# A change to a kernel

A Trainium2 kernel in Tile for eight cores. Each change is traced through the code before it is run; then its result is given, and at the end why.

## The inputs

From the reference program:

~~~python
D_MODEL = 2048
BATCH = 1
SEQ = 256
DEPTH = 2
HEAD_DIM = 128
N_Q_HEADS = 12
N_KV_HEADS = 4
GROUP = N_Q_HEADS // N_KV_HEADS
N_MEM_HEADS = 4
MEM_LEN = 256
WINDOW = 128
SW_BLOCK = 128
MOBA_BLOCK = 256
MOBA_TOPK = 3
MOBA_Q_CHUNK = 16
D_FF = 4 * D_MODEL
N_A_LAYERS = DEPTH // 2
N_B_LAYERS = DEPTH - N_A_LAYERS
ALPHA = (2 * DEPTH) ** 0.25
BETA = (8 * DEPTH) ** -0.25
LN_EPS = 1e-5
NEG_INF = -1e30
Q_W = N_Q_HEADS * HEAD_DIM
KV_W = N_KV_HEADS * HEAD_DIM
MQ_W = N_MEM_HEADS * HEAD_DIM
MIX_W = Q_W + MQ_W
IN_A_W = Q_W + 2 * KV_W + MQ_W
kernel_name = "yoco_swa_sink_moba_memory_deepnorm"
_drawn_inputs = setup_float32
def setup_float32(seed: int = 0) -> dict:
    key = jax.random.key(0)
    ks = jax.random.split(key, 12)
    nrm = jax.random.normal
    s = D_MODEL ** -0.5
    x = nrm(ks[0], (BATCH, SEQ, D_MODEL), jnp.float32)
    mem = nrm(ks[1], (BATCH, MEM_LEN, D_MODEL), jnp.float32)
    col_a = jnp.concatenate([jnp.ones((Q_W + KV_W,)), jnp.full((KV_W,), BETA),
                             jnp.ones((MQ_W,))]).astype(jnp.float32)
    w_in_a = nrm(ks[2], (N_A_LAYERS, D_MODEL, IN_A_W), jnp.float32) * s * col_a
    sinks_a = nrm(ks[3], (N_A_LAYERS, N_Q_HEADS), jnp.float32) * 0.5
    w_q_b = nrm(ks[4], (N_B_LAYERS, D_MODEL, MIX_W), jnp.float32) * s
    col_kv = jnp.concatenate([jnp.ones((KV_W,)), jnp.full((KV_W,), BETA)]).astype(jnp.float32)
    w_kv_shared = nrm(ks[5], (D_MODEL, 2 * KV_W), jnp.float32) * s * col_kv
    col_m = jnp.concatenate([jnp.ones((MQ_W,)), jnp.full((MQ_W,), BETA)]).astype(jnp.float32)
    w_mem_kv = nrm(ks[6], (DEPTH, D_MODEL, 2 * MQ_W), jnp.float32) * s * col_m
    w_o = nrm(ks[7], (DEPTH, MIX_W, D_MODEL), jnp.float32) * (MIX_W ** -0.5) * BETA
    w_up = nrm(ks[8], (DEPTH, D_MODEL, D_FF), jnp.float32) * s
    w_down = nrm(ks[9], (DEPTH, D_FF, D_MODEL), jnp.float32) * (D_FF ** -0.5) * BETA
    ln_g = 1.0 + 0.02 * nrm(ks[10], (DEPTH, 2, D_MODEL), jnp.float32)
    ln_b = 0.02 * nrm(ks[11], (DEPTH, 2, D_MODEL), jnp.float32)
    return {"x": x, "mem": mem, "w_in_a": w_in_a, "sinks_a": sinks_a, "w_q_b": w_q_b,
            "w_kv_shared": w_kv_shared, "w_mem_kv": w_mem_kv, "w_o": w_o,
            "w_up": w_up, "w_down": w_down, "ln_g": ln_g, "ln_b": ln_b}
def setup_float32(seed=0):
    import zlib
    import numpy as np
    out = dict(_drawn_inputs(seed))
    spreads = {}
    factors = {'mem': 4.319, 'sinks_a': 8.0, 'w_mem_kv': 3.655}
    for name, (base, spread) in spreads.items():
        noise = np.random.default_rng([zlib.crc32(name.encode()), seed]).standard_normal(out[name].shape)
        drawn = base * np.exp(spread * noise) if base else spread * noise
        out[name] = __import__('jax').numpy.asarray(drawn.astype(out[name].dtype))
    for name, factor in factors.items():
        out[name] = (out[name] * factor).astype(out[name].dtype)
    return out
def setup_inputs():
    return {k: jnp.asarray(v).astype(jnp.bfloat16) for k, v in setup_float32(0).items()}
~~~

## The kernel

This version passes the check below.

~~~python
import numpy as np
import ml_dtypes
import concourse.bass as bass
from concourse import mybir
BF = mybir.dt.bfloat16
F32 = mybir.dt.float32
ALU = mybir.AluOpType
ACTF = mybir.ActivationFunctionType
ALPHA = 4.0 ** 0.25
EPS = 1e-5
SCALE = 128.0 ** -0.5
GROUPS = [list(range(8))]
DEPTH_Q = 3
PE_TREE = ((0, 0), (1, 1), (2, 0), (3, 1))
KORD = list(range(0, 16, 2)) + list(range(1, 16, 2))
def input_shard_spec():
    c = ("core_a", "core_b", "hbm")
    return {
        "mem": (None, None, c),
        "w_mem_kv": (None, None, ("hbm", "core_a", "core_b")),
        "w_up": (None, None, c),
        "w_down": (None, c, None),
    }
def _tables():
    slopes = (2.0 ** (-8.0 * np.arange(1, 13) / 12.0)).astype(np.float32)
    per = np.zeros((8, 128, 6), np.float32)
    sel = np.zeros((8, 13, 2), np.float32)
    for r in range(8):
        p, par = r // 2, r % 2
        ha = 3 * p + par
        pair = [slopes[ha], slopes[3 * p + 2] if par else np.float32(0.0)]
        for i in range(2):
            hi = pair[i].astype(ml_dtypes.bfloat16).astype(np.float32)
            per[r, :, 2 * i] = -hi
            per[r, :, 2 * i + 1] = -(pair[i] - hi)
        per[r, :, 4] = par
        per[r, :, 5] = 1.0 - par
        sel[r, ha, 0] = -1.0
        sel[r, 3 * p + 2 if par else 12, 1] = -1.0
    return per, sel.astype(ml_dtypes.bfloat16)
def kernel(tc, ins, outs):
    nc = tc.nc
    V, S, T, SP, G = nc.vector, nc.scalar, nc.tensor, nc.sync, nc.gpsimd
    per_np, sel_np = _tables()
    per_d = nc.inline_tensor(per_np, name="tab_per")
    sel_d = nc.inline_tensor(sel_np, name="tab_sel")
    x = ins["x"]
    with (
        tc.sbuf_pool(name="w", bufs=1) as wp,
        tc.sbuf_pool(name="act", bufs=1) as ap,
        tc.sbuf_pool(name="wk", bufs=2) as wk,
        tc.psum_pool(name="ps", bufs=1) as ps,
    ):
        paced = []
        depth_q = [DEPTH_Q]
        def dma(out, in_, cost=1):
            ins_ = SP.dma_start(out=out, in_=in_)
            paced.append(ins_)
            depth = depth_q[0]
            if len(paced) > depth:
                tc.add_manual_dep(
                    ins_.ins,
                    paced[-1 - depth].ins.name,
                    mybir.DependencyInfo(mybir.DependencyClass.Sync, mybir.DependencyReason.DATA),
                    reason="bound the queue ahead of exchanges",
                )
            return ins_
        def load(shape, dt, src, name, pool=ap, eng=SP):
            t = pool.tile(shape, dt, name=name)
            eng.dma_start(out=t[:], in_=src)
            return t
        memn = ap.tile([128, 2, 256], BF, name="memn", tag="hx_m")
        ident_t = ap.tile([128, 128], BF, name="ident")
        ident = ident_t[:]
        xn = [wk.tile([128, 2048], BF, name="y") for b in range(2)]
        xd = []
        def load_x(eng, b):
            for c in range(2):
                xd.append(
                    eng.dma_start(
                        out=xn[b][:, 1024 * c : 1024 * c + 1024],
                        in_=x[0, 128 * b : 128 * b + 128, 1024 * c : 1024 * c + 1024],
                    )
                )
        SP.dma_start(out=memn[:], in_=ins["mem"][0].rearrange("(h t) c -> t h c", t=128))
        load_x(S, 0)
        load_x(S, 1)
        wm = []
        def load_mem(l):
            m_ = wp.tile([128, 16, 128], BF, name=f"wm{l}")
            for k in range(2):
                dma(
                    m_[:, 8 * k : 8 * k + 8, :],
                    ins["w_mem_kv"][l].rearrange("(j k) c -> j k c", k=16)[:, 8 * k : 8 * k + 8, :],
                )
            wm.append(m_)
        load_mem(0)
        pid = SP.partition_id()
        par = pid % 2
        pr = pid // 2
        prs = {"T": None, "S": None, "V": None}
        for e, eng in (("T", T), ("S", S), ("V", V)):
            prs[e] = eng.snap(eng.partition_id() // 2).with_bounds(min_val=0, max_val=3)
        ha = SP.snap(3 * pr + par).with_bounds(min_val=0, max_val=11)
        gb_t = ap.tile([32, 512], BF, name="gb_in")
        G.dma_start(out=gb_t[:, 0:256], in_=ins["ln_g"].rearrange("l i (f n) -> (l i f) n", n=256))
        G.dma_start(out=gb_t[:, 256:512], in_=ins["ln_b"].rearrange("l i (f n) -> (l i f) n", n=256))
        S.preload_act_table_set("natural_log_exp_and_others")
        cb = ap.tile([128, 4, 128], BF, name="cb")
        dtab = [cb[:, 2:4, :], cb[:, 1:3, :], cb[:, 0:3:2, :]]
        gsel = []
        grp = ap.tile([16, 128], F32, name="grp")
        bm = ap.tile([128, 128], F32, name="bm")
        def affine(out, pattern, op, fill, base=0, mult=1):
            G.affine_select(
                out=out, in_=out, pattern=pattern, compare_op=op, fill=fill, base=base, channel_multiplier=mult
            )
        G.memset(ident, 0.0)
        affine(ident, [[-1, 128]], ALU.not_equal, 1.0)
        G.memset(grp[:], 0.0)
        affine(grp[:], [[0, 8], [-1, 16]], ALU.not_equal, 1.0)
        def dist_tables():
            neg = -1e33
            for n, base in ((0, -128), (1, -128), (2, 0)):
                t = cb[:, n, :]
                G.iota(t, [[1, 128]], base=base, channel_multiplier=-1, allow_small_or_imprecise_dtypes=True)
            affine(cb[:, 1, :], [[1, 128]], ALU.is_gt, neg, 0, -1)
            affine(cb[:, 2, :], [[-1, 128]], ALU.is_ge, neg)
            G.memset(cb[:, 3, :], neg)
            g_ = ap.tile([32, 4, 128], BF, name="gsel", tag="hx_m")
            G.memset(g_[:], 1.0)
            affine(g_[:], [[128, 4], [1, 128]], ALU.is_ge, 0.0, 0, -16)
            affine(g_[:], [[-128, 4], [-1, 128]], ALU.is_ge, 0.0, 15, 16)
            gsel.append(g_)
        S.preload_act_table_set("natural_log_exp_and_others")
        def load_cols(tile_ap, src2d, off, parts):
            n = 16 // parts
            for k in range(parts):
                dma(
                    tile_ap[:, n * k : n * k + n, :],
                    src2d[128 * n * k : 128 * n * (k + 1), bass.ds(off, 128)].rearrange("(k j) c -> j k c", j=128),
                )
        WA = ins["w_in_a"][0]
        QB = ins["w_q_b"][0]
        KVB = ins["w_kv_shared"]
        offb_a = SP.snap(2560 + 128 * pr - par * (2304 - 256 * pr)).with_bounds(min_val=256, max_val=2944)
        offb_b = SP.snap(1536 + 128 * pr - par * (1280 - 256 * pr)).with_bounds(min_val=256, max_val=1920)
        kvo = SP.snap(128 * pr + 512 * par).with_bounds(min_val=0, max_val=896)
        wq, wkv, wo = [], [], []
        wup, wdn = [], []
        def load_kv(l):
            kv_ = wp.tile([128, 16, 128], BF, name=f"wkv{l}", tag="wkv")
            load_cols(kv_, WA if l == 0 else KVB, kvo + 1536 if l == 0 else kvo, 2 + 2 * l)
            wkv.append(kv_)
        def load_q(l, i):
            q_ = wp.tile([128, 16, 128], BF, name=f"wq{l}{i}", tag=f"wq{i}")
            qs, ob = (WA, offb_a) if l == 0 else (QB, offb_b)
            load_cols(q_, qs, ob if i else 128 * ha, 2 + 2 * l)
            if i == 0:
                wq.append([])
            wq[l].append(q_)
        def load_wo(l):
            o_ = [wp.tile([128, 2048], BF, name=f"wo{l}{i}", tag=f"wo{i}") for i in range(2)]
            for i, off in enumerate((128 * ha, offb_b)):
                for c in range(2):
                    cs = slice(1024 * c, 1024 * c + 1024)
                    dma(o_[i][:, cs], ins["w_o"][l][bass.ds(off, 128), cs])
            wo.append(o_)
        def load_up(l):
            u_ = []
            for c in range(4):
                halves = []
                for hf in range(2):
                    t = wp.tile([128, 8, 256], BF, name=f"wu{l}{c}{hf}", tag=f"wu{c}{hf}")
                    for k in range(2):
                        r0 = 1024 * hf + 512 * k
                        dma(
                            t[:, 4 * k : 4 * k + 4, :],
                            ins["w_up"][l, r0 : r0 + 512, 256 * c : 256 * c + 256].rearrange("(k j) c -> j k c", j=128),
                        )
                    halves.append(t)
                u_.append(halves)
            wup.append(u_)
        def load_down(l):
            d_ = []
            for n in range(4):
                halves = []
                for hf in range(2):
                    t = wp.tile([128, 4, 512], BF, name=f"wd{l}{n}{hf}", tag=f"wd{n}{hf}")
                    for k in range(2):
                        r0 = 512 * hf + 256 * k
                        dma(
                            t[:, 2 * k : 2 * k + 2, :],
                            ins["w_down"][l, r0 : r0 + 256, 512 * n : 512 * n + 512].rearrange(
                                "(k j) c -> j k c", j=128
                            ),
                        )
                    halves.append(t)
                d_.append(halves)
            wdn.append(d_)
        per = load([128, 6], F32, per_d[bass.ds(pid, 1), :, :].rearrange("o p c -> (o p) c"), "per")
        sel = load([13, 2], BF, sel_d[bass.ds(pid, 1), :, :].rearrange("o p c -> (o p) c"), "sel")
        sk = ap.tile([13, 1], BF, name="sk")
        V.memset(sk[:], -1e30)
        SP.dma_start(out=sk[0:12, :], in_=ins["sinks_a"].rearrange("o h -> h o"))
        load_kv(0)
        depth_q[0] = 5
        load_q(0, 0)
        depth_q[0] = DEPTH_Q
        load_q(0, 1)
        load_wo(0)
        xtok = x[0].rearrange("t (f n) -> t f n", n=256)
        hown = [
            load([128, 256], BF, xtok[bass.ds(16 * pid + 128 * b, 16), :, :].rearrange("t f n -> f t n"), f"hx{b}")
            for b in range(2)
        ]
        load_up(0)
        depth_q[0] = 4
        load_down(0)
        depth_q[0] = DEPTH_Q
        load_mem(1)
        load_kv(1)
        load_q(1, 0)
        load_q(1, 1)
        load_wo(1)
        load_up(1)
        load_down(1)
        def bank(tag, n, shape, dt=F32):
            return ps.tile(shape, dt, tag=tag, name=tag, bufs=n)
        ev, od = per[:, 4:5], per[:, 5:6]
        recv = [[ap.tile([128, 8, 256], BF, name=f"recv{i}{b}")[:] for b in range(2)] for i in range(2)]
        gath1 = ap.tile([128, 2, 2048], BF, name="gath1")
        gath0 = ap.tile([128, 2, 2048], BF, name="gath0")
        gath = [[g_[:, b, :] for b in range(2)] for g_ in (gath0, gath1)]
        xt = gath1[:].rearrange("p b (k t) -> p (b k) t", t=256)
        memt = ap.tile([128, 16, 256], BF, name="memt")
        rmv = [ap.tile([128, 8, 256], BF, name=f"rmv{l}") for l in range(2)]
        warm = ap.tile([128, 512], BF, name="warm")
        V.memset(warm[:], 0.0)
        rkv = [ap.tile([128, 8, 128], BF, name=f"rkv{b}") for b in range(2)]
        bufs = recv[0] + recv[1] + [gath0[:], gath1[:], memt[:], rmv[0][:], rmv[1][:], rkv[0][:], rkv[1][:]]
        with tc.collective(replica_groups=GROUPS, shared_outs=bufs, sems=30) as cc:
            sems = list(cc.sems)
            def gather(dst, src, how="R p e -> S p R e", sizes=None):
                s = sems.pop(0)
                inc = cc.remote_dma_broadcast_einops(dst, src, remote_sem=s, repeat=how, sizes=sizes)
                cc.wait_inc(s, inc, acquire=[dst])
            def scatter_chunk(dst, y, n, s):
                return cc.remote_dma_broadcast_einops(
                    dst[32 * n : 32 * n + 32],
                    y[:, 512 * n : 512 * n + 512],
                    remote_sem=s,
                    rearrange="R (S t) (f n) -> S (f t) R n",
                    sizes=dict(t=16, f=2),
                )
            ev_t = {}
            clock = [0.0]
            def sig(name, delay=0.0):
                ev_t[name] = clock[0] + delay
            def keep_warm(gap):
                bk = bank("acc", 2, [128, 512])
                for _ in range(int(gap / 0.28)):
                    T.matmul(bk[:], lhsT=warm[:, 0:128], rhs=warm[:], start=True, stop=True)
            def run(streams):
                live = [[g, 0.0, None, 0] for g in streams]
                while live:
                    best = None
                    for n, st in enumerate(live):
                        at = st[1]
                        if st[2] is not None:
                            if st[2] not in ev_t:
                                continue
                            at = max(at, ev_t[st[2]])
                        key = (max(at, clock[0]), st[3], n)
                        if best is None or key < best[0]:
                            best = (key, st)
                    (at, _, _), st = best
                    if at - clock[0] > 0.6:
                        keep_warm(at - clock[0] - 0.4)
                    clock[0] = at
                    try:
                        cost, delay, wait, low = next(st[0])
                    except StopIteration:
                        live.remove(st)
                        continue
                    clock[0] += cost
                    st[1:] = [clock[0] + delay, wait, low]
            locked, locked_a = [False], [False]
            def take():
                while locked[0]:
                    yield go(0, 0.1)
                locked[0] = True
            def go(cost=0.0, delay=0.0, wait=None, low=0):
                return cost, delay, wait, low
            slo = ap.tile([128, 2, 2, 128], BF, name="slo")
            def slopes_in():
                for i in range(2):
                    for j in range(2):
                        V.tensor_scalar(slo[:, i, j, :], ident, per[:, 2 * i + j : 2 * i + j + 1], None, ALU.mult)
            def gains_in():
                yield go(0, 0, "y00", 1)
                pb = bank("m", 2, [128, 512])
                T.matmul(pb[:, 0:128], lhsT=grp[:], rhs=grp[:], start=True, stop=True)
                S.activation(bm[:], pb[:, 0:128], ACTF.Copy, scale=1.0 / 2048.0)
                yield go(0.2, 0, None, 1)
                for i in range(4):
                    pg = bank("m", 2, [128, 512])
                    T.matmul(pg[:], lhsT=gsel[0][:, i, :], rhs=gb_t[:], start=True, stop=True)
                    (V.tensor_copy if i % 2 else S.copy)(gb[:, i].rearrange("p a n -> p (a n)"), pg[:])
                    yield go(0.3, 0, None, 0)
            gb = ap.tile([128, 4, 2, 256], BF, name="gb")
            mt = ap.tile([128, 2, 256], BF, name="mt")
            ktb = [ap.tile([128, 2, 128], F32, name=f"ktb{l}") for l in range(2)]
            vb = [ap.tile([128, 2, 128], BF, name=f"vb{l}") for l in range(2)]
            kta = [ap.tile([128, 2, 128], BF, name=f"kta{l}") for l in range(2)]
            va = [ap.tile([128, 2, 128], BF, name=f"va{l}") for l in range(2)]
            for l in range(2):
                G.memset(kta[l][:, 1, :], 0.0)
                G.memset(va[l][:, 1, :], 0.0)
            def x_transpose(b, q):
                pt = bank("acc", 2, [128, 4, 128], BF)
                for i in range(4):
                    kb = 4 * q + i
                    T.transpose(pt[:, i, :], xn[b][:, 128 * kb : 128 * kb + 128], ident)
                dst = xt[:, 4 * q : 4 * q + 4, 128 * b : 128 * b + 128]
                if q % 2:
                    S.copy(dst, pt[:])
                else:
                    V.tensor_copy(dst, pt[:])
            def mem_transpose():
                dst = memt[:].rearrange("p (kk c) t -> p kk c t", c=2)
                for c in range(2):
                    pt = bank("m", 2, [128, 2, 128], BF)
                    for h in range(2):
                        T.transpose(pt[:, h, :], memn[:, h, c::2], ident)
                    S.copy(mt[:, c, :], pt[:].rearrange("p h t -> p (h t)"))
                    gather(dst[:, :, c, :], mt[:, c, :], "R (jj kk) t -> S (R jj) kk t", dict(jj=16, kk=8))
            def ht_view(ap_):
                v = ap_.rearrange("p (c r f t) -> p c f r t", c=2, f=8, r=8)
                return lambda kb: v[:, kb % 2, kb // 2]
            def pick(eng, t, i):
                return t[:, bass.ds(2 * prs[eng] + i, 1), :].rearrange("p o t -> p (o t)")
            def mem_kv(l):
                pk = bank("m", 2, [128, 512])
                for kb in KORD:
                    T.matmul(
                        pk[:, 0:256],
                        lhsT=wm[l][:, kb, :],
                        rhs=memt[:, kb, :],
                        start=kb == KORD[0],
                        stop=kb == KORD[-1],
                    )
                    if kb in (6, 14, 7, 15):
                        yield go(0.5)
                mk = wk.tile([128, 256], BF, name="mk", bufs=1)
                S.copy(mk[:], pk[:, 0:256])
                if l:
                    yield go(0, 0, "r10")
                gather(rmv[l][:], mk[:])
                V.tensor_scalar(ktb[l][:].rearrange("p h t -> p (h t)"), pk[:, 0:256], od, None, ALU.mult)
            def mem_v(l):
                pv = bank("m", 2, [128, 2, 128], BF)
                for h in range(2):
                    T.transpose(pv[:, h, :], pick("T", rmv[l], 1)[:, 128 * h : 128 * h + 128], ident)
                if l:
                    V.tensor_scalar(vb[l][:], pv[:], od, None, ALU.mult)
                else:
                    V.scalar_tensor_tensor(vb[l][:], pv[:], od, vb[l][:], ALU.mult, ALU.add)
                sig(f"mem{l}", 0.5)
            def kv_proj(l, ht, n, cost):
                pk = bank("m", 2, [128, 512])
                ko = KORD if l else range(16)
                for kb in ko:
                    T.matmul(pk[:, 0:n], lhsT=wkv[l][:, kb, :], rhs=ht(kb), start=kb == ko[0], stop=kb == ko[-1])
                yield go(cost)
                kv = wk.tile([128, 256], BF, name="kv", bufs=1)
                S.copy(kv[:, 0:n], pk[:, 0:n])
                return kv
            def q_proj(l, ht, n, i, cost, mid=None, tag="acc"):
                pq = bank(tag, 2, [128, 512])
                ko = KORD if l else range(16)
                for kb in ko:
                    T.matmul(pq[:, 0:n], lhsT=wq[l][i][:, kb, :], rhs=ht(kb), start=kb == ko[0], stop=kb == ko[-1])
                    if mid and kb == 7:
                        yield go(cost / 2)
                        mid()
                        cost = cost / 2
                yield go(cost)
                q = wk.tile([128, 256], F32 if i else BF, name=f"q{i}")
                S.activation(q[:, 0:n], pq[:, 0:n], ACTF.Copy, scale=-SCALE)
                return q
            def kv_in(l, b):
                pv = bank("m", 2, [128, 128], BF)
                T.transpose(pv[:], pick("T", rkv[b], 1), ident)
                (V.tensor_copy if l else S.copy)(kta[l][:, b, :], pick("V" if l else "S", rkv[b], 0))
                V.scalar_tensor_tensor(ktb[l][:, b, :], pick("V", rkv[b], 0), ev, ktb[l][:, b, :], ALU.mult, ALU.add)
                S.copy(va[l][:, b, :], pv[:])
                if l:
                    V.scalar_tensor_tensor(vb[l][:, b, :], pv[:], ev, vb[l][:, b, :], ALU.mult, ALU.add)
                else:
                    V.tensor_scalar(vb[l][:, b, :], pv[:], ev, None, ALU.mult)
            def bias(l, b):
                tab = dtab[0] if b == 0 else dtab[1 + l]
                pls = []
                for i in range(2):
                    pl = bank("up" if l == 0 and b else "lg", 2, [128, 512])
                    for j in range(2):
                        T.matmul(pl[:, 0:256], lhsT=slo[:, i, j, :], rhs=tab, start=j == 0, stop=False)
                    if l == 0:
                        T.matmul(
                            pl[:, 256:257],
                            lhsT=sk[:].to_broadcast([13, 128]),
                            rhs=sel[:, i : i + 1],
                            start=False,
                            stop=False,
                        )
                    pls.append(pl)
                return pls
            def attn(l, b, qt, q0, pls):
                n = 257 if l == 0 else 256
                kt, vv = (kta[l], ktb[l]), (va[l], vb[l])
                nm = wk.tile([128, 2], F32, name="nm")
                den = wk.tile([128, 2], F32, name="den")
                pe = wk.tile([128, 2, 257], F32, name="pe")
                pn = wk.tile([128, 2, 256], BF, name="pn")
                for i in range(2):
                    T.matmul(
                        pls[i][:, 0:256],
                        lhsT=qt[i][:, q0 : q0 + 128],
                        rhs=kt[i][:].rearrange("p h t -> p (h t)"),
                        start=False,
                        stop=True,
                    )
                for i in range(2):
                    V.tensor_reduce(nm[:, i : i + 1], pls[i][:, 0:n], axis=mybir.AxisListType.X, op=ALU.min)
                    S.activation(
                        pe[:, i, 0:n],
                        pls[i][:, 0:n],
                        ACTF.Exp,
                        bias=nm[:, i : i + 1],
                        scale=-1.0,
                        accum_out=den[:, i : i + 1],
                    )
                yield go(1.1 if l == 0 else 0.7, 1.2)
                for i in range(2):
                    V.reciprocal(den[:, i : i + 1], den[:, i : i + 1])
                    V.tensor_scalar(pn[:, i, :], pe[:, i, 0:256], den[:, i : i + 1], None, ALU.mult)
                yield go(0, 0.9)
                if l:
                    locked_a[0] = False
                pt = bank("m", 2, [128, 4, 128], BF)
                pts = wk.tile([128, 4, 128], BF, name="pts")
                for i in range(2):
                    for h in range(2):
                        T.transpose(pt[:, 2 * i + h, :], pn[:, i, 128 * h : 128 * h + 128], ident)
                if l:
                    S.copy(pts[:], pt[:])
                else:
                    S.copy(pts[:, 0:2, :], pt[:, 0:2, :])
                    V.tensor_copy(pts[:, 2:4, :], pt[:, 2:4, :])
                yield go(0.4, 0.7)
                at = wk.tile([128, 2, 128], BF, name="at")
                po = bank("m", 2, [128, 2, 128])
                for i in range(2):
                    for h in range(2):
                        T.matmul(po[:, i, :], lhsT=vv[i][:, h, :], rhs=pts[:, 2 * i + h, :], start=h == 0, stop=h == 1)
                S.copy(at[:], po[:])
                yield go(0.4, 0.7)
                return at
            def rows_out(s, b, mm, cost, low):
                y = wk.tile([128, 2048], BF, name="y")
                rv = recv[s % 2][b]
                sem = sems.pop(0)
                inc = 0
                for n in range(4):
                    yp = bank("up" if (s, b) == (2, 0) else "acc", 2, [128, 512])
                    for part in range(4 if low else 2):
                        mm(n, yp, part)
                        yield go(cost / (4 if low else 2), 0, None, -1 if (s, b, n) == (1, 1, 3) or (s, b, n, part) == (1, 1, 2, 3) else low)
                    S.copy(y[:, 512 * n : 512 * n + 512], yp[:])
                    inc += scatter_chunk(rv, y, n, sem)
                cc.wait_inc(sem, inc, acquire=[rv])
                sig(f"y{s}{b}")
            def out_proj(l, b, at):
                def mm(n, yp, i):
                    T.matmul(
                        yp[:],
                        lhsT=at[:, i, :],
                        rhs=wo[l][i][:, 512 * n : 512 * n + 512],
                        start=i == 0,
                        stop=i == 1,
                    )
                yield from rows_out(2 * l, b, mm, 0.6 if l else 0.95, 0)
            def up(l, ht):
                ut = wk.tile([128, 8, 128], BF, name="ut")
                for g in range(2):
                    pu = bank("up", 2, [128, 4, 128])
                    for i in range(4):
                        m = 4 * g + i
                        for kb in KORD:
                            T.matmul(
                                pu[:, i, :],
                                lhsT=wup[l][m // 2][kb // 8][:, kb % 8, 128 * (m % 2) : 128 * (m % 2) + 128],
                                rhs=ht(kb),
                                start=kb == KORD[0],
                                stop=kb == KORD[-1],
                            )
                            if kb in (14, 15):
                                yield go(0.525, 0, None, 1)
                    r = wk.tile([128, 4, 128], F32, name="r")
                    for c in range(2):
                        S.activation(r[:, 2 * c : 2 * c + 2], pu[:, 2 * c : 2 * c + 2], ACTF.Relu)
                    for c in range(2):
                        S.activation(ut[:, 4 * g + 2 * c : 4 * g + 2 * c + 2, :], r[:, 2 * c : 2 * c + 2], ACTF.Square)
                return ut
            def down(l, b, ut):
                def mm(n, yp, part):
                    for k in range(2 * part, 2 * part + 2):
                        T.matmul(
                            yp[:],
                            lhsT=ut[:, k, :],
                            rhs=wdn[l][n][k // 4][:, k % 4, :],
                            start=k == 0,
                            stop=k == 7,
                        )
                yield from rows_out(2 * l + 1, b, mm, 2.1, 1)
            def norm(s, b):
                rv = recv[s % 2][b]
                yield go(0, 3.2 if (s, b) in PE_TREE else 3.0)
                sig(f"r{s}{b}")
                if (s, b) in PE_TREE:
                    bk = bank("acc", 2, [128, 512])
                    t3 = bk[:, 0:256]
                    for r in range(8):
                        T.matmul(t3, lhsT=ident, rhs=rv[:, r, :], start=r == 0, stop=r == 7)
                    yield go(1.0)
                    yield from take()
                else:
                    yield from take()
                    t1 = wk.tile([128, 4, 256], BF, name="t1")
                    V.tensor_tensor(t1[:], rv[:, 0:4, :], rv[:, 4:8, :], ALU.add)
                    t2 = wk.tile([128, 2, 256], BF, name="t2")
                    V.tensor_tensor(t2[:], t1[:, 0:2, :], t1[:, 2:4, :], ALU.add)
                    t3_ = wk.tile([128, 256], F32, name="t3")
                    t3 = t3_[:]
                    V.tensor_tensor(t3, t2[:, 0, :], t2[:, 1, :], ALU.add)
                z = wk.tile([128, 256], F32, name="z")
                st = wk.tile([128, 2], F32, name="st")
                V.scalar_tensor_tensor(z[:], hown[b][:], ALPHA, t3, ALU.mult, ALU.add, accum_out=st[:, 0:1])
                sq = wk.tile([128, 256], F32, name="sq", bufs=1)
                V.scalar_tensor_tensor(sq[:], z[:], 1.0, z[:], ALU.mult, ALU.mult, accum_out=st[:, 1:2])
                yield go(0, 1.1 if (s, b) in PE_TREE else 2.7)
                pst = bank("m", 2, [128, 512])
                T.matmul(pst[:, 0:2], lhsT=bm[:], rhs=st[:], start=True, stop=True)
                mv = wk.tile([128, 2], F32, name="mv")
                mean = pst[:, 0:1]
                V.tensor_scalar(mv[:, 0:1], mean, mean, pst[:, 1:2], ALU.mult, ALU.subtract)
                V.tensor_scalar(mv[:, 0:1], mv[:, 0:1], 0.0, EPS, ALU.min, ALU.subtract)
                S.activation(mv[:, 1:2], mv[:, 0:1], ACTF.Ln, scale=-1.0)
                S.activation(mv[:, 1:2], mv[:, 1:2], ACTF.Exp, scale=-0.5)
                zg = wk.tile([128, 256], F32, name="zg")
                V.scalar_tensor_tensor(zg[:], z[:], mean, gb[:, s, 0, :], ALU.subtract, ALU.mult)
                h = ap.tile([128, 256], BF, name=f"h{s}{b}", tag=f"h{b}")
                V.scalar_tensor_tensor(h[:], zg[:], mv[:, 1:2], gb[:, s, 1, :], ALU.mult, ALU.add)
                gt = gath[s % 2][b]
                if s == 3:
                    locked[0] = False
                    gv = gt.rearrange("p (r n) -> p r n", r=8)
                    gather(gv, h[:], "R (f t) e -> S (t f) R e", dict(f=8, t=16))
                    yield go(0, 2.0)
                    o_ = outs[0][0, 128 * b : 128 * b + 128, :].rearrange("(r t) (f n) -> (t f) r n", r=8, f=8)
                    for c in range(2):
                        (SP if c else S).dma_start(out=o_[:, 4 * c : 4 * c + 4], in_=gv[:, 4 * c : 4 * c + 4])
                    return None
                yield go(0, 2.3)
                hs = wk.tile([128, 2, 128], BF, name="hs")
                gc = gt.rearrange("p (c r n) -> p c r n", c=2, r=8)
                for c in range(2):
                    pt = bank("m", 2, [128, 128], BF)
                    T.transpose(pt[:], h[:, 128 * c : 128 * c + 128], ident)
                    V.tensor_copy(hs[:, c, :], pt[:])
                    gather(gc[:, c], hs[:, c, :])
                locked[0] = False
                sig(f"a{s}{b}", 0.1)
                hf = ap.tile([128, 256], F32, name=f"hf{s}{b}", tag=f"hf{b}")
                V.scalar_tensor_tensor(hf[:], zg[:], mv[:, 1:2], gb[:, s, 1, :], ALU.mult, ALU.add)
                hown[b] = hf
                sig(f"h{s}{b}", 2.6)
                yield go(0.1, 2.6)
                return ht_view(gt)
            qt0, pls0 = [], []
            def start():
                yield go(0, 2.0)
                mem_transpose()
                dist_tables()
                yield go(1.0)
                for b in range(2):
                    for q in range(4):
                        x_transpose(b, q)
                    yield go(2.0)
                slopes_in()
                for b in range(2):
                    pls0.append(bias(0, b))
                yield go(1.0)
                xr = lambda kb: xt[:, kb, :]
                kv = yield from kv_proj(0, xr, 256, 3.0)
                for b in range(2):
                    gather(rkv[b][:], kv[:, 128 * b : 128 * b + 128])
                yield go(1.0)
                yield from mem_kv(0)
                yield go(1.0)
                qt0.append((yield from q_proj(0, xr, 256, 0, 2.5)))
                def own_kv():
                    kv_in(0, 0)
                    kv_in(0, 1)
                qt0.append((yield from q_proj(0, xr, 256, 1, 2.5, own_kv)))
                sig("q0", 0.5)
                yield go(0, 0.6)
                mem_v(0)
                yield go(0.3, 0.2)
                sig("q1", 0.4)
            def later_mem():
                yield go(0, 0, "y10")
                yield from mem_kv(1)
                yield go(0, 4.0)
                mem_v(1)
            def block(b):
                yield go(0, 0, f"q{b}")
                pls = pls0[b]
                at = yield from attn(0, b, qt0, 128 * b, pls)
                yield from out_proj(0, b, at)
                ht = yield from norm(0, b)
                ut = yield from up(0, ht)
                yield go(0, 1.0, None, 1)
                yield from down(0, b, ut)
                ht = yield from norm(1, b)
                kv = yield from kv_proj(1, ht, 128, 1.05)
                gather(rkv[b][:], kv[:, 0:128])
                qt = []
                for i in range(2):
                    qt.append((yield from q_proj(1, ht, 128, i, 1.05, tag="acc" if b else "up")))
                while locked_a[0]:
                    yield go(0, 0.1)
                locked_a[0] = True
                pls = bias(1, b)
                yield go(0.4, 0.2, "mem1")
                kv_in(1, b)
                yield go(0.1, 0.5)
                at = yield from attn(1, b, qt, 0, pls)
                yield from out_proj(1, b, at)
                ht = yield from norm(2, b)
                ut = yield from up(1, ht)
                yield go(0, 1.0, None, 1)
                yield from down(1, b, ut)
                yield from norm(3, b)
            E = mybir.EngineType
            with tc.manual_schedule(engines={E.PE, E.Pool, E.DVE}):
                run([start(), block(0), block(1), later_mem(), gains_in()])
~~~

## The check

Each version is built for the chip and then run in the instruction-level simulator with its race detector on. The run must end, and the outputs must be finite and agree with the reference within bounds. A version can fail by a data race, a semaphore race, a deadlock, NaN or inf, wrong values, a read of memory that it has not written, or a refusal by the build. The simulator fills memory that was never written with NaN and refuses most reads of bytes that still belong to an earlier tile. Tile gives a tile its slot at its first write; tiles of one tag take their slots in the order in which the code first writes them, while other ready work may be reordered; a deadlock over slots is found when the kernel is built.

## Change 1, to the kernel above

~~~diff
--- before.py
+++ after.py
@@ -117,6 +117,7 @@
             )
         G.memset(ident, 0.0)
         affine(ident, [[-1, 128]], ALU.not_equal, 1.0)
+        ia = ap.tile([128, 128], F32, name="ia")
         G.memset(grp[:], 0.0)
         affine(grp[:], [[0, 8], [-1, 16]], ALU.not_equal, 1.0)
         def dist_tables():
@@ -294,6 +295,7 @@
                 return cost, delay, wait, low
             slo = ap.tile([128, 2, 2, 128], BF, name="slo")
             def slopes_in():
+                V.tensor_scalar(ia[:], ident, ALPHA, None, ALU.mult)
                 for i in range(2):
                     for j in range(2):
                         V.tensor_scalar(slo[:, i, j, :], ident, per[:, 2 * i + j : 2 * i + j + 1], None, ALU.mult)
@@ -526,15 +528,21 @@
                 yield from rows_out(2 * l + 1, b, mm, 2.1, 1)
             def norm(s, b):
                 rv = recv[s % 2][b]
-                yield go(0, 3.2 if (s, b) in PE_TREE else 3.0)
-                sig(f"r{s}{b}")
+                folded = s > 0 and (s, b) in PE_TREE
+                yield go(0, 2.5 if (s, b) in PE_TREE else 3.0)
                 if (s, b) in PE_TREE:
                     bk = bank("acc", 2, [128, 512])
                     t3 = bk[:, 0:256]
+                    if folded:
+                        T.matmul(t3, lhsT=ia[:], rhs=hown[b][:], start=True, stop=False)
+                    yield go(0, 0.7)
+                sig(f"r{s}{b}")
+                if (s, b) in PE_TREE:
                     for r in range(8):
-                        T.matmul(t3, lhsT=ident, rhs=rv[:, r, :], start=r == 0, stop=r == 7)
-                    yield go(1.0)
-                    yield from take()
+                        T.matmul(t3, lhsT=ident, rhs=rv[:, r, :], start=r == 0 and not folded, stop=r == 7)
+                    yield go(1.0, 0, "hd11" if (s, b) == (2, 0) else None)
+                    if (s, b) != (2, 0):
+                        yield from take()
                 else:
                     yield from take()
                     t1 = wk.tile([128, 4, 256], BF, name="t1")
@@ -546,10 +554,17 @@
                     V.tensor_tensor(t3, t2[:, 0, :], t2[:, 1, :], ALU.add)
                 z = wk.tile([128, 256], F32, name="z")
                 st = wk.tile([128, 2], F32, name="st")
-                V.scalar_tensor_tensor(z[:], hown[b][:], ALPHA, t3, ALU.mult, ALU.add, accum_out=st[:, 0:1])
                 sq = wk.tile([128, 256], F32, name="sq", bufs=1)
-                V.scalar_tensor_tensor(sq[:], z[:], 1.0, z[:], ALU.mult, ALU.mult, accum_out=st[:, 1:2])
-                yield go(0, 1.1 if (s, b) in PE_TREE else 2.7)
+                if folded:
+                    V.tensor_scalar(z[:], t3, 1.0, 0.0, ALU.mult, ALU.add, accum_out=st[:, 0:1])
+                    S.activation(sq[:], t3, ACTF.Square, accum_out=st[:, 1:2])
+                    yield go(0, 0.7)
+                    if (s, b) == (2, 0):
+                        yield from take()
+                else:
+                    V.scalar_tensor_tensor(z[:], hown[b][:], ALPHA, t3, ALU.mult, ALU.add, accum_out=st[:, 0:1])
+                    V.scalar_tensor_tensor(sq[:], z[:], 1.0, z[:], ALU.mult, ALU.mult, accum_out=st[:, 1:2])
+                    yield go(0, 1.1 if (s, b) in PE_TREE else 2.7)
                 pst = bank("m", 2, [128, 512])
                 T.matmul(pst[:, 0:2], lhsT=bm[:], rhs=st[:], start=True, stop=True)
                 mv = wk.tile([128, 2], F32, name="mv")
@@ -572,21 +587,24 @@
                     for c in range(2):
                         (SP if c else S).dma_start(out=o_[:, 4 * c : 4 * c + 4], in_=gv[:, 4 * c : 4 * c + 4])
                     return None
+                sig(f"hd{s}{b}", 0.5)
                 yield go(0, 2.3)
                 hs = wk.tile([128, 2, 128], BF, name="hs")
                 gc = gt.rearrange("p (c r n) -> p c r n", c=2, r=8)
+                pt = bank("m", 2, [128, 2, 128], BF)
                 for c in range(2):
-                    pt = bank("m", 2, [128, 128], BF)
-                    T.transpose(pt[:], h[:, 128 * c : 128 * c + 128], ident)
-                    V.tensor_copy(hs[:, c, :], pt[:])
+                    T.transpose(pt[:, c, :], h[:, 128 * c : 128 * c + 128], ident)
+                for c in range(2):
+                    V.tensor_copy(hs[:, c, :], pt[:, c, :])
                     gather(gc[:, c], hs[:, c, :])
                 locked[0] = False
                 sig(f"a{s}{b}", 0.1)
+                yield go(0.1, 1.5)
                 hf = ap.tile([128, 256], F32, name=f"hf{s}{b}", tag=f"hf{b}")
                 V.scalar_tensor_tensor(hf[:], zg[:], mv[:, 1:2], gb[:, s, 1, :], ALU.mult, ALU.add)
                 hown[b] = hf
-                sig(f"h{s}{b}", 2.6)
-                yield go(0.1, 2.6)
+                sig(f"h{s}{b}", 1.0)
+                yield go(0, 1.0)
                 return ht_view(gt)
             qt0, pls0 = [], []
             def start():
~~~

### Trace

1. Hunks, in order.
 - `ia`, an F32 [128,128] tile in pool `ap` (bufs=1), 512 bytes per partition.
 - `slopes_in` writes `ia` on VectorE from `ident`.
 - `norm` head: `folded` for (1,1), (2,0), (3,1); a matmul `ia` by `hown[b]` opens the `acc` bank; `sig(r..)` moves; the tree loses `start` when folded; (2,0) waits on `hd11` and takes the lock later.
 - `norm` statistics: when folded, `z` is a VectorE pass over PSUM and `sq` a ScalarE Square over PSUM, both with accumulators.
 - `norm` tail: `hd` signals, one `m` bank for two transposes, the `hf` write delayed, new delays.

2. Who writes `ia` before its first read? `V.tensor_scalar(ia[:], ident, ALPHA, ...)` runs in `slopes_in`, called from `start()` before `bias(0, b)`. The first read is in norm(1,1), long after. The tile is SBUF and fp32, legal for both engines, and holds sqrt(2) on its diagonal.

3. Are the fold's operands of one type? `hown[b]` starts as BF, but norm(0,b) sets `hown[b] = hf`, F32, before any folded s. So the fold is F32 by F32. The following bf16 matmuls add into the same fp32 bank columns 0:256. `start=True` sits on the fold and is False at r=0; r=7 stops. This gives ALPHA*h plus the sum of eight parts, what the removed instruction computed.

4. Do the statistics agree? `z = t3*1.0` with an add accumulator gives the sum; Square with an accumulator gives the sum of squares, in `st[:,0:1]` and `st[:,1:2]`. `bm` then scales by 1/2048 as before. Both engines read one PSUM bank, which the Trainium skill's PSUM page counts as a collision even for two reads; Tile tracks same-bank pairs of two engines and serializes them. That closes the conflict.

5. Can `acc` (two slots) deadlock? The fold opens a bank, then `yield go(0, 0.7)`. In `run`, a gap above 0.6 calls `keep_warm(0.3)`, and int(0.3/0.28) = 1 matmul needs another `acc` tile. If (1,1) and (2,0) both held banks then, PE would wait on itself. Running the clock from q0 = 0: block 0 gets y00 at 10.5 and y10 near 39.9. Block 1's down takes priority -1 at its twelfth part, giving y11 near 62.95 and a fold due at 65.45. Block 0's out_proj runs 64.05 to 66.45, so y20 = 66.45 and its fold is due at 68.95. Block 1 folds at 66.45, trees at 67.15 to 68.15, and reads the bank at once. The (2,0) fold follows at 68.95. The holds do not overlap; each warm matmul gets the other slot.

6. Can the `hd11` wait stick? norm(1,1) emits h near 68.85 and sets `hd11` to about 69.35; (2,0) reaches the wait at 70.65. It then reads its bank, and takes the lock after 71.35; block 1 frees it at 71.15. No cycle.

7. Tail: both transposes go to `pt[:, c, :]`, 512 bytes of one bank, and the two copies follow on VectorE. Two gathers per call remain, so the pops from `sems` number as before. `hf` has one slot per b; the fold reads the old tile before the new write in code, so the release is ordered.

8. Does `ia` fit? The kernel packs tightly (`hx_m` shared, `bufs=1` on `mk`, `kv`, `sq`), so the sum is taken in bytes, with tiles padded to 32 bytes per partition.
 - `w`: `wm` 8192, `wkv` 4096, `wq` 8192, `wo` 8192, `wu` 32768, `wd` 32768: 94208.
 - `act` before the change: `hx_m` 1024, `ident` 256, `gb_in` 1024, `cb` 1024, `grp` and `bm` 1024, `per`/`sel`/`sk` 96, `hx0/1` 1024, `recv` 16384, `gath` 16384, `memt` 8192, `rmv` 8192, `warm` 1024, `rkv` 4096, `slo` 1024, `gb` 4096, `mt` 1024, `ktb` 2048, `vb`, `kta`, `va` 3072, `h` 1024, `hf` 2048: 74080.
 - `wk`, bufs included: `y` 8192, `mk` and `kv` 1024, `q0` 1024, `q1` 2048, `nm`/`den`/`st`/`mv` 256, `pe` 2080*2 = 4160, `pn` 2048, `pts` 2048, `at` 1024, `ut` 4096, `r` 4096, `t1` 4096, `t2` 2048, `t3` 2048, `z` 2048, `sq` 1024, `zg` 2048, `hs` 1024: 44352.
 Total before: 212640.

9. Against which limit? The Trainium skill's SBUF page gives 224 KiB active less 16 KiB of DMA-descriptor scratch, about 208 KiB, or 212992 bytes. The earlier version leaves 352 bytes. Adding 512 gives 213152, over by 160. No hunk frees a tile: `t1`, `t2`, `t3` remain for the unfolded norms, and `z`, `sq`, `hs` keep their shapes. Without any padding the total would be about 212846, inside; the 32-byte padding of small tiles decides it.

10. Weighing: the arithmetic, bank holds and lock order close. The space total is the one place that does not, and it is met at the build, before any schedule. The margin is narrow and the limit is stated as approximate, so a pass remains possible. The forecast is a refusal for lack of SBUF space, caused by `ia`.

Verdict before the run: the build refuses it (chance of passing: 35 in 100).

### Result

The version was refused by the build.

~~~text
ValueError: Not enough space for pool "wk" with 43.3125 kb per partition, max_allocated=0 in MemoryType.SB. There was 43 kb per partition left
Pool allocated at kernel.py:60
~~~

## Trying a fix

Step 9 found this fault: `ia` pushes SBUF over its limit. The message asks 43.3125 kb for `wk`, step 8's 44352 bytes, and leaves 43 kb, so 320 bytes are missing, not 160. `ia` can take the 512 bytes of `grp` once that is dead.

~~~diff
--- before.py
+++ after.py
@@ -110,5 +110,5 @@
         dtab = [cb[:, 2:4, :], cb[:, 1:3, :], cb[:, 0:3:2, :]]
         gsel = []
-        grp = ap.tile([16, 128], F32, name="grp")
+        grp = ap.tile([16, 128], F32, name="grp", tag="gi")
         bm = ap.tile([128, 128], F32, name="bm")
         def affine(out, pattern, op, fill, base=0, mult=1):
@@ -118,5 +118,5 @@
         G.memset(ident, 0.0)
         affine(ident, [[-1, 128]], ALU.not_equal, 1.0)
-        ia = ap.tile([128, 128], F32, name="ia")
+        ia = ap.tile([128, 128], F32, name="ia", tag="gi")
         G.memset(grp[:], 0.0)
         affine(grp[:], [[0, 8], [-1, 16]], ALU.not_equal, 1.0)
@@ -296,5 +296,4 @@
             slo = ap.tile([128, 2, 2, 128], BF, name="slo")
             def slopes_in():
-                V.tensor_scalar(ia[:], ident, ALPHA, None, ALU.mult)
                 for i in range(2):
                     for j in range(2):
@@ -305,4 +304,5 @@
                 T.matmul(pb[:, 0:128], lhsT=grp[:], rhs=grp[:], start=True, stop=True)
                 S.activation(bm[:], pb[:, 0:128], ACTF.Copy, scale=1.0 / 2048.0)
+                V.tensor_scalar(ia[:], ident, ALPHA, None, ALU.mult)
                 yield go(0.2, 0, None, 1)
                 for i in range(4):
~~~

Sharing one 512-byte slot restores the space total of the passing kernel, 192 bytes inside by the message's count. `grp` is last read by the matmul in `gains_in`; the moved write of `ia` follows it in code, so no slot cycle arises, and norm(1,1) reads `ia` much later. The remaining risk is a fault the build had hidden, in the longer `acc` holds or the accumulators over PSUM, which the trace closes. Chance of passing: 85 in 100.

The patched version passed the check.

The build now finds room and the check passes, so the shared slot cures the fault; it was not run on a chip. The fold, the `hd11` wait and the moved lock stay, though no run tested them alone. What it gives up is an early write of `ia`: it now waits for the `grp` matmul in `gains_in`, still before norm(1,1). No other tile needs mending.

## Why change 1 failed

Tiles of one tag in a pool with `bufs=1`, none of them with a `bufs` of its own, share one slot; a tile with a tag of its own adds its bytes to its pool, however late it is first used, and `act` is open for the whole kernel. This comes from how a tile pool hands out slots. Before the change only the margin protected these lines: 44032 + 512 = 44544 bytes were left for `wk`, 192 more than it needs.

On a chip. The build refuses this version, so no program exists and nothing reaches a chip.

The trace in hindsight. The forecast of a refusal was right, and step 8's byte sum for `wk` is exact.

Step 9: "leaves 352 bytes" is 192 by the message, and "over by 160" is 320. The 160 bytes of difference are not in step 8's sums, which recount correctly; no printed line explains them.

Step 9 also says "the 32-byte padding of small tiles decides it". The padding is 306 bytes (240 in `wk`, 66 in `act`), less than the 320 missing, so without it the version would still be 14 bytes over if the unexplained 160 bytes stay taken; the message does not show that the padding decides it.

The clock times of steps 5 and 6 cannot be confirmed from these runs. The patched version keeps the fold, the `hd11` wait and the lock order, and passed the check, which bears out that nothing deadlocks there.

To carry over. When a change adds a tile with a tag of its own in a kernel whose pools nearly fill the partition, add up all pools open at once in bytes, each tag times its slots, and treat a margin of a few hundred bytes as uncertain because the builder's free space may be smaller than the documented figure.
